# A change to a kernel

A Trainium2 kernel in Tile. Each change is traced through the code before it is run; then its result is given, and at the end why.

## The inputs

From the reference program:

~~~python
D_MODEL = 1024
BATCH = 1
SEQ = 512
DEPTH = 2
N_MIXERS = 4
HEAD_DIM = 64
ROPE_THETA = 500000.0
ROT_DIM = HEAD_DIM // 4
Q_BLOCK = 128
A_HEADS = 16
A_KV_HEADS = 4
A_WINDOW = 128
B_HEADS = 16
B_Q_RANK = 384
B_KV_RANK = 256
B_NOPE = 64
B_ROPE = 32
B_V = 64
C_HEADS = 16
C_KV_HEADS = 4
C_CMP_LEN = 32
C_CMP_STRIDE = 16
C_CMP_HIDDEN = 128
C_SEL_LEN = 64
C_N_SEL = 16
C_WINDOW = 512
D_HEADS = 8
D_SUB = 64
M_GROUPS = 4
M_PER_GROUP = 8
M_EXPERTS = M_GROUPS * M_PER_GROUP
M_TOPK = 2
M_HIDDEN = 512
LN_EPS = 1e-5
RMS_EPS = 1e-6
D_MIX = D_MODEL
N_GROUPS = 4
GROUP_WIDTH = D_MIX // N_GROUPS
N_HEADS_GROUP = GROUP_WIDTH // HEAD_DIM
CONF_KERNEL = 31
SHORT_KERNEL = 3
FFN_KERNEL = 3
D_FF = 2816
BLOCK_Q = 128
RET_CHUNK = 128
ROPE_BASE = 10000.0
NORM_EPS = 1e-6
N_IN_SLICES = 12
D_IN = N_IN_SLICES * GROUP_WIDTH
_drawn_inputs = setup_inputs
def setup_inputs(seed=0):
    out = dict(first_inputs(seed))
    for name, value in second_inputs(seed + 1).items():
        if name != "x":
            out[name + "_2"] = value
    return out
def setup_inputs(seed=0):
    import zlib
    import numpy as np
    out = dict(_drawn_inputs(seed))
    spreads = {}
    factors = {'b_q_norm': 7.01, 'b_kv_norm': 3.987, 'conf_dw_b_2': 2.848, 'conf_ln_b_2': 5.999}
    for name, (base, spread) in spreads.items():
        noise = np.random.default_rng([zlib.crc32(name.encode()), seed]).standard_normal(out[name].shape)
        drawn = base * np.exp(spread * noise) if base else spread * noise
        out[name] = jnp.asarray(drawn.astype(out[name].dtype))
    for name, factor in factors.items():
        out[name] = (out[name] * factor).astype(out[name].dtype)
    return out
~~~

## The kernel

This version passes the check below. Parts that the changes do not touch are left out, as marked.

~~~python
import math
from contextlib import ExitStack
import numpy as np
import concourse.bass as bass
import concourse.tile as tile
from concourse import mybir
from concourse.bass import ds
F32 = mybir.dt.float32
F32R = mybir.dt.float32r
BF16 = mybir.dt.bfloat16
I32 = mybir.dt.int32
AF = mybir.ActivationFunctionType
ALU = mybir.AluOpType
AX = mybir.AxisListType.X
PSUM = bass.MemoryType.PSUM
T = 512
D = 1024
NT = 4
BIG = 1.0e30
LOW = -3.0e38
ALPHA = (2 * 2) ** 0.25
LN_EPS = 1e-5
RMS_EPS = 1e-6
NE = 32
CAP = 64
NB = 34
NWT = 17
OVERFLOW = True
FF = 2816
# ... lines 30 to 33 left out
    def rope_table(inv):
        ang = (pos[:, None] * inv[None, :].astype(f)).astype(f).astype(np.float64)
        cos, sin = np.cos(ang).astype(f), np.sin(ang).astype(f)
        t = np.stack([np.concatenate([cos, cos], 1), np.concatenate([-sin, sin], 1)], 1)
        n = t.shape[2]
        return np.ascontiguousarray(t.reshape(NT, 128, 2, n).transpose(1, 0, 2, 3).reshape(128, NT * 2 * n))
    def inv_rope(rot):
        half = rot // 2
        return (f(1.0) / np.power(f(500000.0), np.arange(half, dtype=f) * f(2.0 / rot), dtype=f)).astype(f)
# ... lines 43 to 70 left out
    def __init__(self, b, n):
        self.tiles = []
        self.grow(b, n)
    def grow(self, b, n):
        for i in range(0, n, 2):
            if n - i >= 2:
                self.tiles.append((b.bt([128, 2, T], F32R, "xh"), b.bt([128, 2, T], F32R, "xl")))
            else:
                t = b.bt([128, 2, T], F32R, "xhl")
                self.tiles.append((t[:, 0:1], t[:, 1:2]))
    def pair(self, k):
        return self.tiles[k // 2]
    def __getitem__(self, k):
        h, l = self.tiles[k // 2]
        return h[:, k % 2], l[:, k % 2]
class Build:
    def __init__(self, tc, I, out, ctx):
        self.tc, self.nc, self.I, self.out = tc, tc.nc, I, out
        nc = self.nc
        pool = lambda n, **k: ctx.enter_context(tc.tile_pool(name=n, bufs=1, **k))
        self.cst = pool("cst")
        self.bigp = pool("bigp")
        self.wtp = pool("wtp")
        self.smp = pool("smp")
# ... lines 95 to 97 left out
        self.live = self.stream = self.n = 0
        self.queue, self.ready, self.taken = [], [], []
        self.h = [self.cst.tile([128, D], F32, name=f"h{c}") for c in range(NT)]
        self.mhalf = self.cst.tile([128, 1], F32, name="mhalf")
# ... lines 102 to 105 left out
    def late_consts(self):
        for n, w in (("ones", 128), ("iota", CAP), ("desc", 8), ("upper", 128), ("blk", 128), ("blk2", 2)):
            setattr(self, n, self.const("t_" + n, [128, w]))
        self.ident16 = self.cst.tile([128, 128], BF16, name="ident16")
        self.nc.vector.tensor_copy(self.ident16, self.ident)
    def const(self, name, shape):
        t = self.cst.tile(shape, F32, name=name)
        self.nc.sync.dma_start(t, self.I[name])
        return t
    def nm(self, p):
        self.n += 1
        return f"{p}{self.n}"
    def bt(self, shape, dt=F32, name="b"):
        self.live += 1
        assert self.live <= NB, "big slots"
        return self.bigp.tile(shape, dt, name=self.nm(name), tag="big", bufs=NB)
    def free(self, n=1):
        self.live -= n
        assert self.live >= 0
        self.pump()
    def wt(self, shape, dt=F32, name="w"):
        return self.wtp.tile(shape, dt, name=self.nm(name), tag="wt", bufs=NWT)
    def sm(self, cols, name="s"):
        if cols <= 16:
            return self.smp.tile([128, cols], F32, name=self.nm(name), tag="sm", bufs=40)
        return self.smp.tile([128, cols], F32, name=self.nm(name), tag="sml", bufs=8)
    def ps(self, shape, name="p", dt=F32):
        return self.psp.tile(shape, dt, name=self.nm(name), tag="ps", bufs=8)
    def push(self, specs, cap):
        self.queue.extend((sp, cap) for sp in specs)
        self.pump()
    def recap(self, cap):
        self.queue = [(sp, cap) for sp, _ in self.queue]
        self.pump()
    def pump(self):
        while self.queue:
            (parts, shape, split), cap = self.queue[0]
            cost = 2 if split else 1
            if self.live + cost + split > NB or self.stream + cost > cap:
                return
            self.queue.pop(0)
            self.live += cost
            self.stream += cost
            self.ready.append((self.load(parts, shape, split), cost))
    def load(self, parts, shape, split):
        nc = self.nc
        st = self.bigp.tile(shape, F32, name=self.nm("st"), tag="big", bufs=NB)
# ... lines 153 to 156 left out
        hi = self.bigp.tile(shape, F32R, name=self.nm("hi"), tag="big", bufs=NB)
        lo = self.bigp.tile(shape, F32R, name=self.nm("lo"), tag="big", bufs=NB)
# ... lines 159 to 164 left out
    def take(self):
        assert self.ready, (self.live, self.stream)
        t, cost = self.ready.pop(0)
        self.taken.append(cost)
        return t
    def done(self):
        n = sum(self.taken)
        self.taken = []
        self.stream -= n
        self.free(n)
    def spec(self, ap, k0, nk, c0, n):
        src = ap[k0 * 128:(k0 + nk) * 128, c0:c0 + n].rearrange("(k p) c -> p k c", p=128)
        return ([(lambda t: t, src)], [128, nk, n], True)
    def spec_tm(self, ap, c0, n=512, ks=None):
        ks = list(range(ap.shape[0] // 128)) if ks is None else ks
        return [self.spec(ap, ks[i], min(2, len(ks) - i), c0, n) for i in range(0, len(ks), 2)]
    def mm3(self, p, ah, al, bh, bl, first, last):
        nc = self.nc
        nc.tensor.matmul(p, ah, bh, start=first, stop=False)
        nc.tensor.matmul(p, ah, bl, start=False, stop=False)
        nc.tensor.matmul(p, al, bh, start=False, stop=last)
# ... lines 186 to 219 left out
    def fm(self, xT, consume):
        hi, lo = self.take()
        p = self.ps([128, T])
        for k in range(8):
            self.mm3(p, hi[:, k], lo[:, k], xT[k][0], xT[k][1], k == 0, k == 7)
        self.done()
        consume(p)
    def split_to(self, hi, lo, src):
        self.nc.scalar.activation(hi, src, AF.Copy)
        self.nc.vector.tensor_tensor(out=lo, in0=src, in1=hi.bitcast(F32), op=ALU.subtract)
    def rstd(self, var, eps, out=None):
        nc = self.nc
        n = var.shape[1]
        r = self.sm(n)
        nc.gpsimd.tensor_scalar(r, var, eps, None, op0=ALU.add)
        nc.gpsimd.tensor_tensor(r, r, self.mhalf.to_broadcast([128, n]), op=ALU.pow)
        return r
    def brow(self, *vs):
        t = self.bt([128, D], F32, "gb")
        n = 0
        for v in vs:
            w = v.shape[-1]
            self.nc.sync.dma_start(t[:, n:n + w], v.rearrange("(o d) -> o d", o=1).broadcast_to([128, w]))
            n += w
        return t
    def ln_chunk(self, c, gb):
        nc = self.nc
        h = self.h[c]
        st = self.sm(12)
        for j in range(2):
            nc.vector.bn_stats(st[:, 6 * j:6 * j + 6], h[:, 512 * j:512 * j + 512])
        mv = self.sm(2)
        nc.vector.bn_aggr(mv, st)
        r = self.rstd(mv[:, 1:2], LN_EPS)
        nc.vector.scalar_tensor_tensor(h, h, mv[:, 0:1], gb[0], op0=ALU.subtract, op1=ALU.mult)
        nc.vector.scalar_tensor_tensor(h, h, r, gb[1], op0=ALU.mult, op1=ALU.add)
# ... lines 256 to 268 left out
    def later(self, c, fn):
        self.tq.append((c, fn))
    def flush(self, upto=NT):
        while self.tq and self.tq[0][0] <= upto:
            self.tq.pop(0)[1]()
    def rope(self, x, tab, nh, half):
        nc = self.nc
        n = nh * half * 2
        tmp = self.sm(n) if n <= 128 else self.wt([128, n], F32, "rp")
        tmp = tmp.rearrange("p (h d) -> p h d", d=2 * half)
        cos = tab[:, 0:1, :].to_broadcast([128, nh, 2 * half])
        s0 = tab[:, 1:2, 0:half].to_broadcast([128, nh, half])
        s1 = tab[:, 1:2, half:2 * half].to_broadcast([128, nh, half])
        nc.vector.tensor_tensor(out=tmp[:, :, 0:half], in0=x[:, :, half:2 * half], in1=s0, op=ALU.mult)
        nc.vector.tensor_tensor(out=tmp[:, :, half:2 * half], in0=x[:, :, 0:half], in1=s1, op=ALU.mult)
        nc.vector.tensor_tensor(out=x, in0=x, in1=cos, op=ALU.mult)
        nc.vector.tensor_tensor(out=x, in0=x, in1=tmp, op=ALU.add)
    def step(self, n=1):
        for _ in range(n):
            next(self.bg, None)
    def weave(self, *gens):
        gens = list(gens)
        while gens:
            for g in list(gens):
                try:
                    next(g)
                except StopIteration:
                    gens.remove(g)
    def specs_a(self):
        w = self.I["a_w_in"][0]
        s = self.spec_tm(w, 1024) + self.spec_tm(w, 0) + self.spec_tm(w, 512)
        wo = self.I["a_w_o"][0]
        o = []
        for half in range(2):
            for gp in range(2):
                v = wo[gp * 512:(gp + 1) * 512, half * 512:(half + 1) * 512].rearrange("(q f d) c -> q d f c", q=2, f=4)
                for f in (0, 2):
                    o.append(([((lambda t, q=q: t[q * 64:(q + 1) * 64]), v[q][:, f:f + 2]) for q in range(2)], [128, 2, 512], True))
        return s, o
    def layer_a(self):
        nc, I = self.nc, self.I
# ... lines 310 to 313 left out
        self.ident = self.const("t_ident", [128, 128])
        self.push(s[:4], 20)
        rt = self.wt([128, NT, 2, 16], F32, "rt")
        nc.sync.dma_start(rt.rearrange("p a b c -> p (a b c)"), I["t_rope_a"])
# ... lines 318 to 320 left out
        nc.sync.dma_start(sink, I["a_sinks"][0:1].broadcast_to([128, 16]))
        self.push(s[4:], 16)
        self.push(o, 12)
        xT = self.xT = XT(self, 8)
        for c in range(NT):
# ... lines 326 to 328 left out
        def eat(dst, nh):
            def f(t, p):
                d = dst[t // 2][:, t % 2]
                nc.scalar.copy(d, p)
                self.rope(d[:, :nh * 64].rearrange("p (h d) -> p h d", d=64)[:, :, 0:16], rt[:, t], nh, 8)
            return f
        k8 = list(range(8))
        for _ in self.tm_block(xT, k8, eat(kv, 4), lag=0):
            pass
        self.late_consts()
        for _ in self.tm_block(xT, k8, eat(qq[0], 8)):
# ... lines 340 to 348 left out
        def tr_q(q):
            qTs = [self.bt([128, 2, T], F32, "qT") for _ in range(2)]
            qT.extend(qTs[j // 2][:, j % 2] for j in range(4))
            for j in range(4):
                p = self.ps([128, T])
                for t in range(NT):
                    nc.tensor.transpose(p[:, t * 128:(t + 1) * 128], qq[q][t // 2][:, t % 2, j * 128:(j + 1) * 128], self.ident)
                (nc.vector.tensor_copy if j % 2 else nc.scalar.copy)(qT[4 * q + j], p)
# ... lines 357 to 372 left out
    def attn_a(self, q, qT, kT, kv, oT, mask, sink):
# ... lines 374 to 376 left out
        for b in range(NT + 1):
            cur = None
            if b < NT:
# ... lines 380 to 384 left out
                for g in range(2):
                    for i in range(2):
                        pe[g, i] = self.ps([128, 2, 256])
                    for m in range(2):
                        for i in range(2):
                            r = slice(i * 64, (i + 1) * 64)
                            nc.tensor.matmul(pe[g, i][:, m, :wd], qT[4 * q + 2 * g + m][r, bs], kT[2 * q + g][r, kb0:kb0 + wd], start=True, stop=True)
                mx, nm, es, sums = self.sm(8), self.sm(8), self.sm(8), self.sm(8)
                hs = slice(8 * q, 8 * q + 8)
                P = {}
# ... lines 395 to 402 left out
            if prev is not None:
                P0, nkb = prev
                PT = []
# ... lines 406 to 413 left out
            if b < NT:
                nc.vector.scalar_tensor_tensor(nm, mx, scale, sink[:, hs], op0=ALU.mult, op1=ALU.max)
                nc.vector.tensor_tensor(out=es, in0=sink[:, hs], in1=nm, op=ALU.subtract)
                nc.vector.tensor_scalar(nm, nm, -1.0, None, op0=ALU.mult)
                for h in range(8):
                    x = P[h][:, :wd]
                    nc.scalar.activation(x, x, AF.Exp, bias=nm[:, h:h + 1], scale=scale, accum_out=sums[:, h:h + 1])
                nc.scalar.activation(es, es, AF.Exp)
            yield
# ... lines 423 to 442 left out
    def proj_ln(self, oT, gb, side, at, nfree):
        nc = self.nc
        def eat(half):
            def f(t, p):
                hc = self.h[t][:, half * 512:(half + 1) * 512]
                nc.vector.scalar_tensor_tensor(hc, hc, ALPHA, p, op0=ALU.mult, op1=ALU.add)
                if half:
                    self.ln_chunk(t, gb)
                    self.after(t)
            return f
        k8 = list(range(8))
        main = self.tm_block_k(oT, k8, eat(0))
        for i, _ in enumerate(side):
            for _ in range(at.get(i, 0)):
                next(main)
        for _ in main:
            pass
        self.free(nfree)
        self.recap(NB)
        for _ in self.tm_block(oT, k8, eat(1), lag=2):
            pass
        self.free(2)
    def specs_moe(self, l):
        g, u, d = self.I["moe_w_gate"][l], self.I["moe_w_up"][l], self.I["moe_w_down"][l]
        s = []
        for p in range(NE // 2):
            for w in (g, u):
                for k in (0, 2, 4, 6):
                    for e in (2 * p, 2 * p + 1):
                        s.append(([(lambda t: t, w[e].rearrange("(p k) c -> p k c", k=8)[:, k:k + 2])], [128, 2, 512], False))
            for k in range(4):
                for e in (2 * p, 2 * p + 1):
                    s.append(([(lambda t: t, d[e].rearrange("(p k) c -> p k c", k=4)[:, k:k + 1])], [128, 1, 1024], False))
        return s
    def moe_begin(self, l):
        nc, I = self.nc, self.I
        self.hh = [self.bt([128, D], F32R, "hh") for _ in range(NT)]
        self.hl = [self.bt([128, D], F32R, "hl") for _ in range(NT)]
        self.wr = self.rt.tile([128, 8, 36], F32, name=self.nm("wr"), tag="wr")
        nc.sync.dma_start(self.wr[:, :, 0:4], I["moe_w_group"][l].rearrange("(k p) c -> p k c", p=128))
        nc.sync.dma_start(self.wr[:, :, 4:36], I["moe_w_expert"][l].rearrange("(k p) c -> p k c", p=128))
        self.L = self.rt.tile([128, NT, 36], F32, name=self.nm("L"), tag="L")
    def moe_chunk(self, c):
        nc = self.nc
        h = self.h[c]
        xs = []
        for j in range(2):
            p = self.ps([128, 4, 128])
            for k in range(4):
                d0 = (4 * j + k) * 128
                nc.tensor.transpose(p[:, k], h[:, d0:d0 + 128], self.ident)
            x = self.wt([128, 4, 128], F32, "xr")
            (nc.vector.tensor_copy if j else nc.scalar.copy)(x, p)
            xs.append(x)
        pl = self.ps([128, 128])
        for k in range(8):
            nc.tensor.matmul(pl[:36], self.wr[:, k], xs[k // 4][:, k % 4], start=(k == 0), stop=(k == 7))
        lt = self.sm(128)
        nc.vector.tensor_copy(lt[:36], pl[:36])
        p2 = self.ps([128, 36])
        nc.tensor.transpose(p2, lt[:36], self.ident[:36, :36])
        nc.vector.tensor_copy(self.L[:, c], p2)
    def moe_parts(self, c):
        nc = self.nc
        nc.scalar.activation(self.hh[c], self.h[c], AF.Copy)
        nc.gpsimd.tensor_tensor(out=self.hl[c], in0=self.h[c], in1=self.hh[c].bitcast(F32), op=ALU.subtract)
    def rtile(self, shape):
        n = int(np.prod(shape[1:]))
        t = self.rt.tile([128, n], F32, name=self.nm("r"), tag="rs" if n <= 32 else "rb", bufs=8 if n <= 32 else 4)
        if len(shape) == 3:
            return t.rearrange("p (a b) -> p a b", a=shape[1])
        return t.rearrange("p (a b c) -> p a b c", a=shape[1], b=shape[2])
    def first_max(self, out, x, n, shape):
        nc = self.nc
        m = self.sm(NT)
        nc.vector.tensor_reduce(m, x, axis=AX, op=ALU.max)
        nc.vector.tensor_tensor(out=out, in0=x, in1=m[:, :, None].to_broadcast(shape), op=ALU.is_equal)
        nc.vector.tensor_tensor(out=out, in0=out, in1=self.desc[:, None, 0:n].to_broadcast(shape), op=ALU.mult)
        k = self.sm(NT)
        nc.vector.tensor_reduce(k, out, axis=AX, op=ALU.max)
        nc.vector.tensor_tensor(out=out, in0=out, in1=k[:, :, None].to_broadcast(shape), op=ALU.is_equal)
        return m
    def route(self):
        nc = self.nc
        L = self.L
# ... lines 528 to 556 left out
        R = self.rt.tile([128, NT, 32], F32, name=self.nm("R"), tag="R")
# ... lines 558 to 575 left out
        Wt = self.rt.tile([128, NT, 32, 3], BF16, name=self.nm("Wt"), tag="Wt")
# ... lines 577 to 581 left out
    def moe_onehot(self, st):
        nc = self.nc
        P = self.wt([128, NT, 2, CAP], F32R, "P")
        sh = [128, NT, 2, CAP]
        nc.vector.tensor_tensor(out=P, in0=st["R"][:, :, :, None].to_broadcast(sh),
                                in1=self.iota[:, None, None, :].to_broadcast(sh), op=ALU.is_equal)
        P16 = self.wt([128, NT, 2 * CAP], BF16, "P16")
        P = P.rearrange("p c e j -> p c (e j)")
        nc.gpsimd.tensor_copy(P16, P.bitcast(F32))
        st["P"], st["P16"] = P, P16
    def moe_gather(self, st):
# ... lines 593 to 614 left out
        C = self.wt([128, NT, 128], F32R, "C")
        nc.scalar.copy(C, pc)
        st.update(xg=xg, ws=ws, C=C)
    def moe_xT(self, st):
        nc = self.nc
        st["xT"] = []
        for kh in range(2):
            p = self.ps([128, 4, 128])
            for k in range(4):
                nc.tensor.transpose(p[:, k], st["xg"][kh][:, k], self.ident)
            x = self.wt([128, 4, 128], F32, "xT")
            (nc.vector.tensor_copy if kh else nc.scalar.copy)(x, p)
            st["xT"].append(x)
    def moe_in(self, st, take):
        nc = self.nc
        p = self.ps([128, 512])
        for k in range(0, 8, 2):
            we = [take(), take()]
            for kk in (k, k + 1):
                for e in range(2):
                    r = slice(e * 64, (e + 1) * 64)
                    nc.tensor.matmul(p[r], st["xT"][kk // 4][:, kk % 4, r], we[e][:, kk - k], start=(kk == 0), stop=(kk == 7))
            self.done()
        return p
    def moe_gate(self, st, take):
        p = self.moe_in(st, take)
        st["sg"] = self.wt([128, 512], F32, "sg")
        self.nc.scalar.activation(st["sg"], p, AF.Silu)
    def moe_up(self, st, take):
        p = self.moe_in(st, take)
        hid = st["hid"] = self.wt([128, 4, 128], F32, "hid")
        self.nc.vector.tensor_tensor(out=hid.rearrange("s k p -> s p k"), in0=st["sg"].rearrange("s (p k) -> s p k", k=4),
                                     in1=p.rearrange("s (p k) -> s p k", k=4), op=ALU.mult)
    def moe_hT(self, st):
        nc = self.nc
        p = self.ps([128, 4, 128])
        for k in range(4):
            nc.tensor.transpose(p[:, k], st["hid"][:, k], self.ident)
        st["hT"] = self.wt([128, 4, 128], F32, "hT")
        nc.scalar.copy(st["hT"], p)
    def moe_down(self, st, take):
        nc = self.nc
        pd = [self.ps([128, 512]) for _ in range(2)]
        for k in range(4):
            we = [take(), take()]
            for j in range(2):
                for e in range(2):
                    r = slice(e * 64, (e + 1) * 64)
                    nc.tensor.matmul(pd[j][r], st["hT"][:, k, r], we[e][:, 0, j * 512:(j + 1) * 512], start=(k == 0), stop=(k == 3))
            self.done()
        st["y"] = []
        for j in range(2):
            yh, yl = self.wt([128, 512], F32R, "yh"), self.wt([128, 512], F32R, "yl")
            nc.scalar.activation(yh, pd[j], AF.Copy, scale=st["ws"])
            nc.vector.scalar_tensor_tensor(yl, pd[j], st["ws"], yh.bitcast(F32), op0=ALU.mult, op1=ALU.subtract)
            st["y"].append((yh, yl))
    def moe_combine(self, st, first, last=None):
        nc = self.nc
        for i in range(8):
            j, c = (i % 2, i // 2) if last else (i // 4, i % 4)
            yh, yl = st["y"][j]
            py = self.ps([128, 512])
            nc.tensor.matmul(py, st["C"][:, c], yh, start=True, stop=False)
            nc.tensor.matmul(py, st["C"][:, c], yl, start=False, stop=True)
            hc = self.h[c][:, j * 512:(j + 1) * 512]
            nc.vector.scalar_tensor_tensor(hc, hc, ALPHA if first else 1.0, py, op0=ALU.mult, op1=ALU.add)
            if last and j:
                last(c)
    def moe_main(self, l, before, last):
        np_ = NE // 2
        sts = [{"R": self.R[:, :, 2 * p:2 * p + 2], "W": self.Wt[:, :, 2 * p:2 * p + 2]} for p in range(np_)]
        self.moe_onehot(sts[0])
        self.moe_gather(sts[0])
        self.moe_xT(sts[0])
        for p, st in enumerate(sts):
            if p == 2:
                self.moe_combine(sts[p - 1], False)
                if OVERFLOW:
                    self.moe_overflow(l)
                self.recap(26)
            nx = sts[p + 1] if p + 1 < np_ else None
            if nx:
                self.moe_onehot(nx)
            else:
                self.free(8)
                before()
            self.moe_gate(st, self.take)
            if p and p != 2:
                self.moe_combine(sts[p - 1], p == 1)
            self.moe_up(st, self.take)
            if nx:
                self.moe_gather(nx)
            self.moe_hT(st)
            if nx:
                self.moe_xT(nx)
            self.moe_down(st, self.take)
        self.moe_combine(sts[-1], False, last)
    def moe_overflow(self, l):
        nc, tc, I = self.nc, self.tc, self.I
        R = self.rt.tile([128, NT, 32], F32, name=self.nm("Rx"), tag="Rx")
        Wt = self.rt.tile([128, NT, 32, 3], BF16, name=self.nm("Wx"), tag="Wx")
        m = self.sm(1)
        nc.vector.tensor_copy(R, self.R)
        nc.vector.tensor_copy(Wt, self.Wt)
        nc.vector.tensor_reduce(m, R.rearrange("p c e -> p (c e)"), axis=AX, op=ALU.max)
        p = self.ps([128, 128])
        nc.tensor.transpose(p[:1], m, self.ident)
        mi = self.rt.tile([1, 1], I32, name=self.nm("mi"), tag="mi")
        nc.vector.tensor_reduce(mi, p[:1], axis=AX, op=ALU.max)
        most = nc.values_load(mi[0:1, 0:1], min_val=0, max_val=T)
        with tc.If(most > CAP):
            with tc.For_i(0, (T - 1) // CAP, 1):
                nc.vector.tensor_scalar(R, R, float(-CAP), None, op0=ALU.add)
                with tc.For_i(0, NE // 2, 1) as p:
                    def dyn():
                        for w in (I["moe_w_gate"][l], I["moe_w_up"][l]):
                            v = w.rearrange("(a two) (p k) c -> a two p k c", two=2, k=8)
                            for k in (0, 2, 4, 6):
                                for e in range(2):
                                    yield v[ds(p, 1), e, :, k:k + 2], [128, 2, 512]
                        v = I["moe_w_down"][l].rearrange("(a two) (p k) c -> a two p k c", two=2, k=4)
                        for k in range(4):
                            for e in range(2):
                                yield v[ds(p, 1), e, :, k:k + 1], [128, 1, 1024]
                    it = dyn()
                    def take():
                        src, shape = next(it)
                        t = self.bigp.tile(shape, F32, name=self.nm("dy"), tag="big", bufs=NB)
                        nc.sync.dma_start(t, src.rearrange("a p k c -> (a p) k c"))
                        return t
                    st = {"R": R[:, :, 0:2], "W": Wt[:, :, 0:2]}
                    self.moe_onehot(st)
                    self.moe_gather(st)
                    self.moe_xT(st)
                    self.moe_gate(st, take)
                    self.moe_up(st, take)
                    self.moe_hT(st)
                    self.moe_down(st, take)
                    self.moe_combine(st, False)
                    tmp = self.rtile([128, NT, 32])
                    nc.vector.tensor_copy(tmp[:, :, 0:30], R[:, :, 2:32])
                    nc.vector.tensor_copy(tmp[:, :, 30:32], R[:, :, 0:2])
                    nc.vector.tensor_copy(R, tmp)
                    tmp = self.rt.tile([128, NT, 32, 3], BF16, name=self.nm("wx"), tag="wx")
                    nc.vector.tensor_copy(tmp[:, :, 0:30], Wt[:, :, 2:32])
                    nc.vector.tensor_copy(tmp[:, :, 30:32], Wt[:, :, 0:2])
                    nc.vector.tensor_copy(Wt, tmp)
    def specs_b(self):
        I = self.I
        w = I["b_w_down"][0]
        a = self.spec_tm(w, 0) + [self.spec(w, 0, 6, 512, 160), self.spec(w, 6, 2, 512, 160)]
        g = []
        for i in range(4):
            uq = I["b_w_uq"][0]
            g += [self.spec(uq, 0, 2, i * 384, 384), self.spec(uq, 2, 1, i * 384, 384)]
            v = I["b_w_ukv"][0].rearrange("(k p) (h n d) -> p k n h d", p=128, n=2, d=64)
            parts = [((lambda t, k=k, n=n: t[:, k, n]), v[:, k, n, 4 * i:4 * i + 4]) for k in range(2) for n in range(2)]
            g.append((parts, [128, 2, 2, 4, 64], True))
        o = self.spec_tm(I["b_w_o"][0], 0) + self.spec_tm(I["b_w_o"][0], 512)
        return a, g, o
    def layer_b(self):
        nc, I = self.nc, self.I
        mask = self.wt([128, 512], F32, "mask")
        nc.sync.dma_start(mask, I["t_mask_b"])
        rt = self.wt([128, NT, 2, 32], F32, "rt")
        nc.sync.dma_start(rt.rearrange("p a b c -> p (a b c)"), I["t_rope_b"])
        gains = self.brow(I["b_q_norm"][0], I["b_kv_norm"][0])
        wd = [self.take() for _ in range(6)]
        cq, ckv = XT(self, 3), XT(self, 2)
        pkr = self.ps([128, T])
        def w(b, k):
            if b == 0:
                hi, lo = wd[k // 2]
                return hi[:, k % 2], lo[:, k % 2]
            hi, lo = wd[4 + k // 6]
            return hi[:, k % 6], lo[:, k % 6]
        def down(t):
            self.flush(t)
            s = slice(t * 128, (t + 1) * 128)
            c0, c1 = self.wt([128, 512], F32, "c0"), self.wt([128, 256], F32, "c1")
            nc.gpsimd.memset(c1[:, 128:160], 0.0)
            jk = self.wt([128, 512], F32, "jk")
            ss = self.sm(4)
            pp = [self.ps([128, 512]), self.ps([128, 512])[:, :160]]
            for b in (1, 0):
                for k in range(8):
                    xh, xl = self.xT[k]
                    self.mm3(pp[b], xh[:, s], xl[:, s], *w(b, k), k == 0, k == 7)
                if b:
                    nc.scalar.copy(c1[:, :128], pp[1][:, :128])
                    nc.vector.tensor_copy(c1[:, 192:224], pp[1][:, 128:160])
                    nc.scalar.activation(jk[:, 0:128], pp[1][:, 0:128], AF.Square, accum_out=ss[:, 2:3])
                    self.rope(c1[:, 192:224].rearrange("p (h d) -> p h d", h=1), rt[:, t], 1, 16)
                    nc.gpsimd.tensor_copy(c1[:, 160:192], c1[:, 192:224])
            nc.scalar.activation(jk[:, :384], pp[0][:, :384], AF.Square, accum_out=ss[:, 0:1])
            nc.scalar.activation(jk[:, 384:512], pp[0][:, 384:512], AF.Square, accum_out=ss[:, 1:2])
            nc.vector.tensor_copy(c0, pp[0])
            nc.vector.tensor_tensor(out=ss[:, 1:2], in0=ss[:, 1:2], in1=ss[:, 2:3], op=ALU.add)
            nc.vector.tensor_scalar(ss[:, 0:1], ss[:, 0:1], 1.0 / 384, None, op0=ALU.mult)
            nc.vector.tensor_scalar(ss[:, 1:2], ss[:, 1:2], 1.0 / 256, None, op0=ALU.mult)
            r = self.rstd(ss[:, 0:2], RMS_EPS)
            nc.vector.scalar_tensor_tensor(c0[:, :384], c0[:, :384], r[:, 0:1], gains[:, 0:384], op0=ALU.mult, op1=ALU.mult)
            nc.vector.scalar_tensor_tensor(c0[:, 384:512], c0[:, 384:512], r[:, 1:2], gains[:, 384:512], op0=ALU.mult, op1=ALU.mult)
            nc.vector.scalar_tensor_tensor(c1[:, 0:128], c1[:, 0:128], r[:, 1:2], gains[:, 512:640], op0=ALU.mult, op1=ALU.mult)
            def rest():
                nc.tensor.transpose(pkr[:96, s], c1[:, 128:224], self.ident)
                p, p2 = self.ps([128, 4, 128]), self.ps([128, 4, 128])
                for f in range(3):
                    nc.tensor.transpose(p[:, f], c0[:, f * 128:(f + 1) * 128], self.ident)
                nc.tensor.transpose(p2[:, 0], c0[:, 384:512], self.ident)
                nc.tensor.transpose(p2[:, 1], c1[:, 0:128], self.ident)
                for x, k, src in ((cq, 0, p[:, 0:2]), (cq, 2, p[:, 2:3]), (ckv, 0, p2[:, 0:2])):
                    hi, lo = x.pair(k)
                    self.split_to(hi[:, :, s], lo[:, :, s], src)
            return rest
        Q, V, K = {}, {}, {}
        ring = [self.bt([128, 2, T], F32, "kr") for _ in range(2)]
        def q_step(g, t, ws):
            if t == 0:
                Q[g] = [self.bt([128, 2, 2, 192], F32, "q") for _ in range(2)]
                ws += [self.take(), self.take()]
            s = slice(t * 128, (t + 1) * 128)
            p = self.ps([128, 512])[:, :384]
            for k in range(3):
                hi, lo = ws[k // 2]
                self.mm3(p, cq[k][0][:, s], cq[k][1][:, s], hi[:, k % 2], lo[:, k % 2], k == 0, k == 2)
            if t == 3:
                self.done()
            d = Q[g][t // 2][:, t % 2]
            nc.scalar.copy(d.rearrange("p j (x d) -> p j x d", d=64)[:, :, 0:3:2],
                           p.rearrange("p (j e d) -> p j e d", j=2, d=96)[:, :, :, 0:64])
            x = p.rearrange("p (j e d) -> p j e d", j=2, d=96)[:, :, :, 64:96]
            o = d[:, :, 64:128].rearrange("p j (e d) -> p j e d", e=2)
            tmp = self.sm(128).rearrange("p (j e d) -> p j e d", j=2, e=2)
            tab = rt[:, t]
            sh = [128, 2, 2, 16]
            nc.vector.tensor_tensor(out=tmp[:, :, :, 0:16], in0=x[:, :, :, 16:32], in1=tab[:, 1:2, None, 0:16].to_broadcast(sh), op=ALU.mult)
            nc.vector.tensor_tensor(out=tmp[:, :, :, 16:32], in0=x[:, :, :, 0:16], in1=tab[:, 1:2, None, 16:32].to_broadcast(sh), op=ALU.mult)
            nc.vector.tensor_tensor(out=o, in0=x, in1=tab[:, 0:1, None, :].to_broadcast([128, 2, 2, 32]), op=ALU.mult)
            nc.gpsimd.tensor_tensor(out=o, in0=o, in1=tmp, op=ALU.add)
        def k_step(u, ws):
            if u % 2 == 0:
                ws.append(self.take())
            hi, lo = ws[0]
            f = lambda t, k: t[:, k, 0, 2 * (u % 2):2 * (u % 2) + 2].rearrange("p h d -> p (h d)")
            p = self.ps([128, T])
            for k in range(2):
                self.mm3(p, f(hi, k), f(lo, k), ckv[k][0], ckv[k][1], k == 0, k == 1)
            nc.vector.tensor_copy(ring[0][:64, u % 2], p[:64])
            nc.vector.tensor_copy(ring[1][64:, u % 2], p[64:])
        def v_step(g, t, ws):
            hi, lo = ws[0]
            if t == 0:
                V[g] = self.bt([128, NT, 4, 64], F32, "v")
            s = slice(t * 128, (t + 1) * 128)
            f = lambda w, k: w[:, k, 1].rearrange("p h d -> p (h d)")
            p = self.ps([128, 512])[:, :256]
            for k in range(2):
                self.mm3(p, ckv[k][0][:, s], ckv[k][1][:, s], f(hi, k), f(lo, k), k == 0, k == 1)
            if t == 3:
                self.done()
            (nc.scalar.copy if t % 2 else nc.vector.tensor_copy)(V[g][:, t].rearrange("p h d -> p (h d)"), p)
        def group(g):
            ws, wk = [], []
            for t in range(NT):
                q_step(g, t, ws)
                yield
            k_step(2 * g, wk)
            yield
            k_step(2 * g + 1, wk)
            yield
            for t in range(NT):
                v_step(g, t, wk)
                yield
        def fill():
            for g in range(4):
                yield from group(g)
            self.free(5)
# ... lines 893 to 895 left out
        def T_(u):
# ... lines 897 to 905 left out
            if u % 2:
                del Q[u // 2]
                self.free(2)
        def blocks(big, small, i):
            return [big[:, 896:1024], small[:, 256 * i:256 * i + 256], big[:, 512:896], big[:, 0:512]]
        def S_(u):
            small = self.wt([128, 512], F32, "Ps")
# ... lines 913 to 915 left out
            for i in range(2):
                big = self.bt([128, D], F32, "P")
                p2, p3 = self.ps([128, 512]), self.ps([128, 512])
                src = [p2[:, 384:512], p1[:, 256 * i:256 * i + 256], p2[:, 0:384], p3]
                dst = blocks(big, small, i)
                m = 96 + 32 * i
                order = (3, 2, 0, 1) if i else (1, 3, 2, 0)
# ... lines 923 to 933 left out
        def E_(u, mx, rs):
            for i in range(2):
                for b in (3, 2, 0, 1):
                    j = 4 * i + b
                    nc.scalar.activation(P[u][i][b], P[u][i][b], AF.Exp, bias=mx[:, j:j + 1], scale=scale, accum_out=rs[:, j:j + 1])
        def N_(u, rs):
            for i in range(2):
                nc.vector.reciprocal(rs[:, 4 * i:4 * i + 4], rs[:, 4 * i:4 * i + 4])
                for b in (3, 2, 1, 0):
                    x, r = P[u][i][b], rs[:, 4 * i + b:4 * i + b + 1]
                    if b == 3:
                        nc.scalar.activation(x, x, AF.Copy, scale=r)
                    else:
                        nc.vector.tensor_scalar(x, x, r, None, op0=ALU.mult)
        def PT_(u):
            PT[u] = self.transpose_causal(P.pop(u))
            self.free(2)
        def PV_(u):
            po = self.causal_pv(PT.pop(u), lambda kb, i: V[u // 2][:, kb, 2 * (u % 2) + i])
            self.split_to(*oT[u], po)
            if u % 2:
                del V[u // 2]
                self.free(1)
# ... lines 957 to 969 left out
        for _ in range(8):
# ... lines 971 to 976 left out
        for _ in range(4):
# ... lines 978 to 1002 left out
    def colparam(self, ap, n):
        r = ap.shape[0] if len(ap.shape) == 2 else 1
        t = self.rt.tile([128, r, n], F32, name=self.nm("cp"), tag=f"cp{r * n}", bufs=8 if r * n < 8 else 2)
        v = ap.rearrange("r (n p) -> p r n", p=128) if len(ap.shape) == 2 else ap.rearrange("(r n p) -> p r n", r=1, p=128)
        for i in range(r):
            self.nc.sync.dma_start(t[:, i], v[:, i])
        return t if len(ap.shape) == 2 else t[:, 0]
    def spec_fm(self, ap, c0):
        return ([(lambda t: t, ap[:, c0:c0 + 128].rearrange("(k p) c -> p k c", p=128))], [128, 8, 128], True)
    MIX_ORDER = (2, 3, 4, 5, 0, 1, 6, 7)
    def specs_mix(self, l):
        w, wo = self.I["w_in_2"][l], self.I["w_out_2"][l]
        fm = lambda *cs: [self.spec_fm(w, c * 128) for c in cs]
        a = fm(2, 3, 0, 1)
        b = fm(4, 6, 5, 7) + self.spec_tm(w, 1024) + self.spec_tm(w, 1536) + fm(20, 21, 22, 23, 16, 17, 18, 19)
        o = self.spec_tm(wo, 0, ks=self.MIX_ORDER) + self.spec_tm(wo, 512, ks=self.MIX_ORDER)
        return a, b, o
    def pre_norm(self, g, c):
        nc = self.nc
        x = self.bt([128, D], F32, "xn")
        ss = self.sm(1)
        nc.scalar.activation(x, self.h[c], AF.Square, accum_out=ss)
        nc.vector.tensor_scalar(ss, ss, 1.0 / D, None, op0=ALU.mult)
        r = self.rstd(ss, RMS_EPS)
        nc.vector.scalar_tensor_tensor(x, self.h[c], r, g, op0=ALU.mult, op1=ALU.mult)
        def f():
            self.t_chunk([x[:, 0:512], x[:, 512:1024]], c)
            self.free(1)
        return f
    def post_half(self, g, src, c, ss, sg):
        nc = self.nc
        jk = self.wt([128, 512], F32, "jk")
        nc.scalar.activation(jk, src, AF.Square, accum_out=ss[:, 0:1])
        nc.vector.tensor_tensor(out=sg, in0=src, in1=g[:, 0:512], op=ALU.mult)
    def post_norm(self, g, src, c, ss, sg):
        nc = self.nc
        jk = self.wt([128, 512], F32, "jk")
        x = self.wt([128, 512], F32, "pn")
        nc.scalar.activation(jk, src, AF.Square, accum_out=ss[:, 1:2])
        nc.vector.tensor_tensor(out=x, in0=src, in1=g[:, 512:1024], op=ALU.mult)
        nc.vector.tensor_scalar(ss[:, 2:3], ss[:, 0:1], ss[:, 1:2], 1.0 / D, op0=ALU.add, op1=ALU.mult)
        r = self.rstd(ss[:, 2:3], RMS_EPS)
        for s, y in ((slice(0, 512), sg), (slice(512, 1024), x)):
            nc.vector.scalar_tensor_tensor(self.h[c][:, s], y, r, self.h[c][:, s], op0=ALU.mult, op1=ALU.add)
    def fm_split(self, n, consume):
        ws = [self.take() for _ in range(n)]
        pp = [self.ps([128, T]) for _ in range(n)]
        for s in (slice(0, 384), slice(384, 512)):
            self.flush(2 if s.start == 0 else 3)
            xT = self.xT
            for (hi, lo), p in zip(ws, pp):
                for k in range(8):
                    self.mm3(p[:, s], hi[:, k], lo[:, k], xT[k][0][:, s], xT[k][1][:, s], k == 0, k == 7)
        self.done()
        for i, p in enumerate(pp):
            consume(i, p)
    def rope_to(self, dst, src, tab, nh, half):
        nc = self.nc
        n = nh * half * 2
        tmp = self.wt([128, n], F32, "rp").rearrange("p (h d) -> p h d", d=2 * half)
        nc.vector.tensor_tensor(out=tmp[:, :, 0:half], in0=src[:, :, half:2 * half], in1=tab[:, 1:2, 0:half].to_broadcast([128, nh, half]), op=ALU.mult)
        nc.vector.tensor_tensor(out=tmp[:, :, half:2 * half], in0=src[:, :, 0:half], in1=tab[:, 1:2, half:2 * half].to_broadcast([128, nh, half]), op=ALU.mult)
        nc.vector.tensor_tensor(out=dst, in0=src, in1=tab[:, 0:1, :].to_broadcast([128, nh, 2 * half]), op=ALU.mult)
        nc.gpsimd.tensor_tensor(out=dst, in0=dst, in1=tmp, op=ALU.add)
    def mix(self, l):
        nc, I = self.nc, self.I
# ... lines 1069 to 1080 left out
        mT.tiles = [None] * 4
        def put(k, hi_src, lo_eng=None):
            if mT.tiles[k // 2] is None:
                mT.tiles[k // 2] = (self.bt([128, 2, T], F32R, "mh"), self.bt([128, 2, T], F32R, "ml"))
            hi, lo = mT[k]
            nc.scalar.activation(hi, hi_src, AF.Copy)
            (lo_eng or nc.vector).tensor_tensor(out=lo, in0=hi_src, in1=hi.bitcast(F32), op=ALU.subtract)
        acc, cin = [], []
        def eat_c(i, p):
            if i < 2:
                x = self.wt([128, T], F32, "ci")
                nc.scalar.activation(x, p, AF.Tanh, scale=0.5)
                cin.append(x)
            else:
                x = cin[i - 2]
                nc.vector.scalar_tensor_tensor(x, x, 1.0, p, op0=ALU.add, op1=ALU.mult)
        def taps():
            for m in range(2):
                a, x = self.wt([128, T], F32, "acc"), cin[m]
                acc.append(a)
                nc.vector.tensor_scalar(a, x, conv[:, 30, m:m + 1], convb[:, m:m + 1], op0=ALU.mult, op1=ALU.add)
                yield
                for s in range(1, 31):
                    nc.vector.scalar_tensor_tensor(a[:, s:], x[:, :T - s], conv[:, 30 - s, m:m + 1], a[:, s:], op0=ALU.mult, op1=ALU.add)
                    yield
# ... lines 1106 to 1113 left out
        def sb(j):
# ... lines 1115 to 1118 left out
            for b in (3, 2, 0, 1):
                for i in range(2):
                    r = slice(i * 64, (i + 1) * 64)
                    nc.tensor.matmul(src[i][b], qT[r, b * 128:(b + 1) * 128], kT[r, :(b + 1) * 128], start=True, stop=True)
            part = lambda big, small, i: [big[:, 896:1024], small[:, i], big[:, 512:896], big[:, 0:512]]
            z, u, m = [], [], []
            for i in range(2):
# ... lines 1126 to 1157 left out
            PT = self.transpose_causal(z)
# ... lines 1159 to 1162 left out
        def eat_v(v, rt_):
            def f(t, p):
                o = 0 if v is vs else 256
                nc.scalar.copy(v[:, t], p[:, o:o + 256])
                d4 = lambda x: x.rearrange("p (h d) -> p h d", d=64)
                self.rope_to(d4(rt_[:, t]), d4(p[:, 256 - o:512 - o]), rot[:, t], 4, 32)
                self.step(5)
            return f
        def eat_s(d, scale):
            def f(p):
                nc.scalar.activation(d, p, AF.Copy, scale=scale)
                self.step(5)
            return f
        S = [sb(0), sb(1)]
# ... lines 1177 to 1208 left out
        def tr_r(j):
            for b in range(2):
                p = self.ps([128, T])
                for t in range(NT):
                    nc.tensor.transpose(p[:, t * 128:(t + 1) * 128], rqt[b][:, t, j * 128:(j + 1) * 128], self.ident)
                (nc.vector.tensor_copy if b else nc.scalar.copy)(rqk[j][:, b], p)
        var = self.ps([128, NT, 2, 2])
        oc = []
        def ret(j):
# ... lines 1218 to 1225 left out
            S = []
            for i in range(2):
                big = self.bt([128, D], F32, "S")
                S.append([big[:, 0:512], big[:, 512:896], small[:, i], big[:, 896:1024]])
            for b in range(NT):
                for i in range(2):
# ... lines 1232 to 1264 left out
        def sc_c(p):
            c = self.wt([128, T], F32, "c")
            nc.scalar.copy(c, p)
            cs.append(c)
        def sc_h(p):
            m = len(ys)
            c = cs[m]
            nc.vector.tensor_tensor(out=c, in0=c, in1=p, op=ALU.mult)
            y = self.wt([128, T], F32, "y")
            nc.vector.tensor_scalar(y, c, scw[:, 2, m:m + 1], None, op0=ALU.mult)
            for s in (1, 2):
                nc.vector.scalar_tensor_tensor(y[:, s:], c[:, :T - s], scw[:, 2 - s, m:m + 1], y[:, s:], op0=ALU.mult, op1=ALU.add)
            ys.append(y)
        def r_g(p):
            sg = self.wt([128, T], F32, "rsg")
            nc.scalar.activation(sg, p, AF.Silu)
            sgs.append(sg)
        def sc_b(m):
            def f(p):
                nc.vector.tensor_tensor(out=ys[m], in0=ys[m], in1=p, op=ALU.mult)
                put(6 + m, ys[m])
            return f
# ... lines 1287 to 1314 left out
        R = [ret(0), ret(1)]
# ... lines 1316 to 1348 left out
        self.gp = self.brow(self.pre) if self.pre is not None else None
        sg, sss = [], []
        def eat0(t, p):
            if t % 2 == 0 and parts is None:
                b = self.bt([128, 2, 512], F32, "sg")
                sg.extend((b[:, 0], b[:, 1]))
            ss = self.sm(3)
            sss.append(ss)
            if parts is not None:
                x = parts[t][:, 0:512]
                nc.vector.tensor_tensor(out=x, in0=x, in1=p, op=ALU.add)
                sg.append(x)
                p = x
            self.post_half(gpost, p, t, ss, sg[t])
        def eat1(t, p):
            if parts is not None:
                x = parts[t][:, 512:1024]
                nc.vector.tensor_tensor(out=x, in0=x, in1=p, op=ALU.add)
                p = x
            self.post_norm(gpost, p, t, sss[t], sg[t])
            self.after(t)
        for _ in self.tm_block_k(xT, order, eat0):
            pass
        for _ in self.tm_block(xT, order, eat1, lag=2):
            pass
        self.free(3 if parts is None else 1)
    def transpose_causal(self, P):
        nc = self.nc
        PT = [[None] * 4, [None] * 4]
        both = None
        for i in range(2):
            for kbs in ((0,), (1, 3), (2,)):
                if kbs == (2,) and i:
                    p, x, o = both
                else:
                    p, x, o = self.ps([128, 512]), self.wt([128, 512], F32, "PT"), 0
                for kb in kbs:
                    n = (NT - kb) * 128
                    for b in range(kb, NT):
                        nc.tensor.transpose(p[:, o + (b - kb) * 128:o + (b - kb + 1) * 128], P[i][b][:, kb * 128:(kb + 1) * 128], self.ident)
                    PT[i][kb] = x[:, o:o + n]
                    o += n
                if kbs == (2,) and i == 0:
                    both = p, x, o
                    continue
                (nc.scalar.copy if (kbs[0] + i) % 2 else nc.vector.tensor_copy)(x[:, :o], p[:, :o])
        return PT
    def causal_pv(self, PT, v):
        po = self.ps([128, T])
        for kb in range(NT):
            for i in range(2):
                self.nc.tensor.matmul(po[i * 64:(i + 1) * 64, kb * 128:], v(kb, i), PT[i][kb], start=(kb == 0), stop=(kb == NT - 1))
        return po
    def specs_ffn(self, l):
        I = self.I
        u, d = I["ffn_up_2"][l], I["ffn_down_2"][l]
        up = lambda i: [self.spec_fm(u, i * 128), self.spec_fm(u, FF + i * 128)]
        dn = lambda ks: self.spec_tm(d, 0, ks=ks) + self.spec_tm(d, 512, ks=ks)
        a = sum((up(i) for i in range(14)), []) + dn(list(range(14)))
        b = sum((up(i) for i in range(14, 22)), [])
        return a, b, dn(list(range(14, 22)))
    def ffn(self, l):
        nc, I = self.nc, self.I
        cw = self.colparam(I["ffn_conv_w_2"][l], 44)
        f = [self.bt([128, D], F32, "f") for _ in range(NT)]
        aT = {}
        cc = []
        def eat(m):
            def g(p):
                y = self.wt([128, T], F32, "cv")
                nc.scalar.activation(y, p, AF.Copy, scale=cw[:, 2, m:m + 1])
                for s in (1, 2):
                    nc.vector.scalar_tensor_tensor(y[:, s:], p[:, :T - s], cw[:, 2 - s, m:m + 1], y[:, s:], op0=ALU.mult, op1=ALU.add)
                cc.append(y)
                if m < 22:
                    nc.scalar.activation(y, y, AF.Silu)
                    return
                a, b = cc[-2:]
                cc.clear()
                nc.gpsimd.tensor_tensor(out=a, in0=a, in1=b, op=ALU.mult)
                t = self.bt([128, 2, T], F32R, "a")
                aT[m - 22] = t[:, 0], t[:, 1]
                self.split_to(t[:, 0], t[:, 1], a)
            return g
        def put(half):
            def g(t, p):
                nc.scalar.copy(f[t][:, half * 512:(half + 1) * 512], p)
            return g
        self.fm_split(2, lambda i, p: eat(22 * i)(p))
        xT = self.xT
        for i in range(1, 14):
            self.fm(xT, eat(i))
            self.fm(xT, eat(22 + i))
        for half in range(2):
            for _ in self.tm_block_k(aT, list(range(14)), put(half)):
                pass
        self.free(14)
        for i in range(14, 22):
            self.fm(xT, eat(i))
            self.fm(xT, eat(22 + i))
        self.free(8)
        self.recap(10)
        self.out_norm(aT, list(range(14, 22)), I["norm_ffn_post_2"][l], f)
        self.free(12)
    def run(self):
        nc, I = self.nc, self.I
        def to_moe(l):
            def f(c):
                if c == 0:
                    self.moe_begin(l)
                    self.push(self.specs_moe(l), 2)
                self.moe_parts(c)
                self.later(c, lambda: self.moe_chunk(c))
            return f
        def to_next(c):
            if c == 0:
                self.xT = None
            f = self.pre_norm(self.gp, c)
            if c == NT - 1:
                self.free(1)
            self.later(c, f)
        for l in range(2):
            self.after = to_moe(l)
            if l == 0:
                self.layer_a()
            else:
                self.layer_b()
            self.flush()
            self.route()
            def before():
                if l == 0:
                    a, g, o = self.specs_b()
                    self.push(a, 12)
                    self.push(g, 16)
                    self.push(o, 8)
                else:
                    a, b, o = self.specs_mix(0)
                    self.push(a, 10)
                    self.push(b + o, 8)
                    self.gp = self.brow(I["norm_mix_pre_2"][0])
                self.gb = [self.brow(I["ln_g"][l, 1]), self.brow(I["ln_b"][l, 1])]
            def last(c):
                self.ln_chunk(c, self.gb)
                if c == NT - 1:
                    self.free(2)
                if l:
                    to_next(c)
                else:
                    if c == 0:
                        self.xT = None
                    self.later(c, lambda: self.t_chunk([self.h[c][:, 0:512], self.h[c][:, 512:1024]], c))
            self.moe_main(l, before, last)
        for l in range(2):
            a, b, o = self.specs_ffn(l)
            self.after = to_next
            self.pre = I["norm_ffn_pre_2"][l]
            self.push(a + b, 8)
            self.push(o, 8)
            self.mix(l)
            if l == 0:
                self.pre = I["norm_mix_pre_2"][1]
                a, b, o = self.specs_mix(1)
                self.push(a + b + o, 8)
            else:
                self.pre = None
                self.after = lambda c: nc.sync.dma_start(self.out[0, c * 128:(c + 1) * 128], self.h[c])
            self.ffn(l)
_INS = ["x", "a_w_in", "a_sinks", "a_w_o", "b_w_down", "b_q_norm", "b_kv_norm", "b_w_uq", "b_w_ukv", "b_w_o",
        "moe_w_group", "moe_w_expert", "moe_w_gate", "moe_w_up", "moe_w_down", "ln_g", "ln_b",
        "norm_mix_pre_2", "norm_mix_post_2", "norm_ffn_pre_2", "norm_ffn_post_2", "w_in_2", "conf_dw_w_2", "conf_dw_b_2",
        "conf_ln_g_2", "conf_ln_b_2", "ret_norm_g_2", "sc_conv_w_2", "w_out_2", "ffn_up_2", "ffn_conv_w_2", "ffn_down_2"]
def kernel(**inputs):
    import concourse.bacc as _bacc
    from concourse.bass_utils import run_bass_kernel_spmd as _run
    nc = _bacc.Bacc("TRN2", target_bir_lowering=False, num_devices=1)
    arrays, aps = {}, {}
    given = {n: np.ascontiguousarray(inputs[n]) for n in _INS}
    given.update(host_constants())
    for name, a in given.items():
        arrays[f"in_{name}_dram"] = a
        aps[name] = nc.dram_tensor(f"in_{name}_dram", a.shape, mybir.dt.from_np(a.dtype), kind="ExternalInput").ap()
    out = nc.dram_tensor("out_0_dram", (1, T, D), F32, kind="ExternalOutput").ap()
    with tile.TileContext(nc) as tc:
        with ExitStack() as ctx:
            Build(tc, aps, out, ctx).run()
    r = _run(nc, [arrays], core_ids=[0])
    return r.results[0]["out_0_dram"]
~~~

## The check

Each version is built for the chip and then run in the instruction-level simulator with its race detector on. The run must end, and the outputs must be finite and agree with the reference within bounds. A version can fail by a data race, a semaphore race, a deadlock, NaN or inf, wrong values, a read of memory that it has not written, or a refusal by the build. The simulator fills memory that was never written with NaN and refuses most reads of bytes that still belong to an earlier tile. Tile gives a tile its slot at its first write; tiles of one tag take their slots in the order in which the code first writes them, while other ready work may be reordered; a deadlock over slots is found when the kernel is built. The race detector takes semaphore waits and drains, with what follows from them, as order. Queue order serves between TensorE's matmuls and transposes, except in the row-tile case below; on another engine it does not order a compute instruction's write after an earlier compute instruction's read, whatever the distance. It also counts as data races, when nothing orders them, two engines on one PSUM bank and 32-partition quadrant, reads included; two matmuls from different row tiles of one tiling mode into one bank and quadrant; and two Pool instructions in which different Q7 cores both read or both write the same 16 partitions, the cores being counted from each operand's start partition. A wait on an engine's compute instruction covers its earlier compute instructions. Most reads of SBUF or PSUM bytes last written under another tensor's name are refused, padding included.

## Change 1, to the kernel above

~~~diff
--- before.py
+++ after.py
@@ -737,9 +737,11 @@
                             for e in range(2):
                                 yield v[ds(p, 1), e, :, k:k + 1], [128, 1, 1024]
                     it = dyn()
+                    dy = [self.bigp.tile([128, 1024], F32, name=self.nm("dy"), tag="big", bufs=NB) for _ in range(4)]
                     def take():
                         src, shape = next(it)
-                        t = self.bigp.tile(shape, F32, name=self.nm("dy"), tag="big", bufs=NB)
+                        dy.append(dy.pop(0))
+                        t = dy[-1].rearrange("p (k c) -> p k c", k=shape[1])
                         nc.sync.dma_start(t, src.rearrange("a p k c -> (a p) k c"))
                         return t
                     st = {"R": R[:, :, 0:2], "W": Wt[:, :, 0:2]}
@@ -1456,7 +1458,7 @@
             def f(c):
                 if c == 0:
                     self.moe_begin(l)
-                    self.push(self.specs_moe(l), 2)
+                    self.push(self.specs_moe(l), 22)
                 self.moe_parts(c)
                 self.later(c, lambda: self.moe_chunk(c))
             return f
~~~

### Trace

**1. The diff, hunk by hunk.**
- Hunk one, in `moe_overflow`: each traced inner body makes four `dy` tiles, `[128, 1024]` F32, pool `bigp`, tag "big", `bufs=NB`. `take()` no longer makes a tile. It rotates the list and returns a 3-D view that a `nc.sync` DMA fills.
- Hunk two, in `to_moe`: the stream cap of the MoE weights goes from 2 to 22, which touches `live`, `stream`, `queue`, `ready` and the "big" slots.
- No PSUM tile, semaphore or other tag is altered by either.

**2. Shape of the view.** A source is `[128, 2, 512]` or `[128, 1, 1024]`. `"p (k c) -> p k c"` with `k=shape[1]` turns 1024 columns into 2×512 or 1×1024. The DMA source after `"a p k c -> (a p) k c"` with `ds(p, 1)` has the same shape. Readers use `we[e][:, kk - k]` with `kk - k` in {0, 1}, and `we[e][:, 0, j * 512:(j + 1) * 512]`, all inside the row. A tile is 4096 bytes per partition, equal to the `[128, D]` F32 tiles already under that tag, so the 34 slots do not grow.

**3. The rotation by hand.** Can a take overwrite weights still needed? `dy.append(dy.pop(0))` followed by `dy[-1]` yields tiles 0, 1, 2, 3, 0, 1, and so on.
- Gate, k=0: tiles 0 and 1, then four matmuls. k=2: tiles 2 and 3. k=4: tiles 0 and 1 again, after the code has emitted the k=0 matmuls. k=6: tiles 2 and 3.
- Up starts at take 8, which is tile 0. Down starts at take 16, tile 0 again, now with the 1×1024 view. The last take is number 23, tile 3.

Within a step the two tiles in `we` are distinct. Each rewrite follows its readers in program order, and both go through the same tile, so Tile puts a wait for the matmuls on the DMA and a wait for the DMA on the next matmuls.

**4. Across loop trips.** The body is traced once, and its first four takes write all four tiles before any read. A second trip writes tile 0 while trip one could still be reading it; the loop's back edge is a drain and an all-engine barrier, so it cannot. All 1024 columns are written on each take, so no byte of a view is unwritten.

**5. Slots at the overflow.** Are four slots free? Previously the 24 `dy` tiles could recycle one another's slots; now four must coexist, since tile 0 lives from take 0 to take 20. `moe_begin` holds 4 `hh` + 4 `hl` = 8. The stream holds at most 22 untaken tiles, kept until p=2 onwards. 8 + 22 + 4 = 34 = `NB`, an exact fit. One other live big tile would make 35, and the loads ahead could not be released until after the `If`: a deadlock.

Which tiles could that be? The `gb` pair is freed by the closing `self.free(2)` of `proj_ln`, and the second `self.gb` is made only in `before()` at p=15, then freed in `last`. The frees of `oT`, `xT` and others in `layer_a` and `layer_b` are in lines left out. The later `self.recap(26)` gives 8 + 26 = 34, consistent with nothing else being live, though not proof of it.

**6. Loads pumped inside the loop.** `moe_in` calls `self.done()` with `taken` empty, so `free(0)` runs `pump()`. Could it place a stream load inside the loop body? The last `done()` of p=1 already refilled to the cap, and `stream + cost > cap` is 22 + 1 > 22, so it returns. `recap(26)` comes after `moe_overflow`, when the `dy` tiles are finished.

**7. The deeper prefetch before p=2.** At c=0 the push follows `moe_begin`, so `live` already counts `hh` and `hl` though chunks 1 to 3 are written later. `self.live + cost + split > NB` stops loads at 34, leaving their slots reserved. Does a later `bt` trip "big slots"? `moe_chunk`, `moe_parts`, `moe_onehot` and `moe_xT` use `wt`, `sm`, `ps`; `route` and `moe_gather` are partly unseen. `before()` frees 8 before its brows.

**8. Stream order.** `ready` is FIFO and the projection specs precede the MoE ones, as with cap 2. Each p<2 step takes two, finishes two and refills two, so `take` always finds a tile.

**9. Weighing.** No order or shape fault is found. The riskiest access is the first write of the fourth `dy` tile, which needs the 34th slot; the cap of 22 with the eight `hh`/`hl` tiles closes it on the printed lines. The rest of the risk is an unseen live tile, which would appear as a deadlock at build. A pass is forecast.

Verdict before the run: it passes the check (chance of passing: 77 in 100).

### Result

The version passed the check.

## Why change 1 passed

A near version deadlocked:

~~~text
DeadlockException: Deadlock detected!
Tile dy549_2522 (needed by I-2438, BassTileConditionalBlock from kernel.py::725) is waiting for a slot of tag 'big' of pool 'bigp' (bufs=34); only 26 of that tag's slots are held (by hh308_1597, hh309_1598, hh310_1599, hh311_1600, hl312_1601, hl313_1602, hl314_1603, hl315_1604, st472_2207, st473_2209, st484_2250, st485_2252, st486_2258, st487_2260, st488_2266, st489_2268, st490_2274, st491_2276, st509_2346, st510_2348, st511_2354, st512_2356, st513_2362, st514_2364, st515_2370, st516_2372), but this control-flow block can't start until as many are free as its body uses.
[cut]
~~~

From that version to this one:

~~~diff
--- before.py
+++ after.py
@@ -738,7 +738,9 @@
                                 yield v[ds(p, 1), e, :, k:k + 1], [128, 1, 1024]
                     it = dyn()
+                    dy = [self.bigp.tile([128, 1024], F32, name=self.nm("dy"), tag="big", bufs=NB) for _ in range(4)]
                     def take():
                         src, shape = next(it)
-                        t = self.bigp.tile(shape, F32, name=self.nm("dy"), tag="big", bufs=NB)
+                        dy.append(dy.pop(0))
+                        t = dy[-1].rearrange("p (k c) -> p k c", k=shape[1])
                         nc.sync.dma_start(t, src.rearrange("a p k c -> (a p) k c"))
                         return t
@@ -1457,5 +1459,5 @@
                 if c == 0:
                     self.moe_begin(l)
-                    self.push(self.specs_moe(l), 18)
+                    self.push(self.specs_moe(l), 22)
                 self.moe_parts(c)
                 self.later(c, lambda: self.moe_chunk(c))
~~~

The risk is the slots that the overflow block must find free before it starts. The near version held 26 "big" slots there, eight `hh`/`hl` and 18 `st`, leaving 8 of 34. Its `take()` made a tile at each call: 8 for gate, 8 for up and 8 for down, 24 in the body. The message states the rule: the block "can't start until as many are free as its body uses". With 8 free the `dy` tile waited. The held stream loads are consumed only by code after the block, so nothing could free them. That the body's demand was the full 24 is likely; the message does not print it.

`dy = [self.bigp.tile([128, 1024], ...) for _ in range(4)]` cuts the demand to four, and `t = dy[-1].rearrange(...)` reuses those four. With `self.push(self.specs_moe(l), 22)` the count is 8 + 22 + 4 = 34, exactly `NB`. `pump()` holds the stream at 22, and `self.recap(26)` comes only after `moe_overflow`.

The reuse is ordered: each pair's matmuls are traced before its tiles are rewritten, Tile tracks both through one tile, and the back edge is a full barrier. Both views cover all 1024 columns.

On a chip. No chip run of this version is shown, and a pass in the simulator leaves that open.

The trace in hindsight. Step 5 decided it with 8 + 22 + 4 = 34. Its premise "the 24 `dy` tiles could recycle one another's slots" is false as a description of the slot demand: with 8 slots free the near version's block still could not start.

Step 4's "first four takes write all four tiles before any read" is false: takes 0 and 1 are read by the k=0 matmuls before takes 2 and 3; each tile is still written before its own read.

Step 7's "`before()` frees 8" is false: `self.free(8)` stands in `moe_main`, just ahead of `before()`. The same step lists `moe_parts` among the users of `wt`, `sm` and `ps`; it makes no tile at all, which leaves the step's point intact.

Step 5 left open, over left-out lines, whether another big tile is live. The near message lists only `hh`, `hl` and `st`, and the pass settles it.

To carry over. When a prefetch cap is raised ahead of a Tile control-flow block whose body uses no more tiles of that tag than its `bufs`, add the slots already held to those of all further tiles, not yet holding a slot, that the block's body uses under that tag, because the block waits for that many free slots before it starts. Reusing a few tiles inside the body lowers that demand.
